# A change to a kernel

A Trainium2 kernel in raw Bass. Each change is traced through the code before it is run; then its result is given, and at the end why.

## The inputs

From the reference program:

~~~python
D_MODEL = 1024
BATCH = 1
SEQ = 256
DEPTH = 2
N_MIXERS = 2
HEAD_DIM = 64
N_HEADS = D_MODEL // HEAD_DIM
N_RWKV = (DEPTH + 1) // 2
N_MOBA = DEPTH // 2
DECAY_LORA = max(32, int(round(1.8 * D_MODEL ** 0.5 / 32)) * 32)
AAA_LORA = max(32, int(round(1.8 * D_MODEL ** 0.5 / 32)) * 32)
GATE_LORA = max(32, int(round(0.6 * D_MODEL ** 0.8 / 32)) * 32)
GN_EPS = HEAD_DIM * 1e-5
MOBA_BLOCK = 256
MOBA_TOPK = 3
Q_CHUNK = 128
ROPE_THETA = 10000.0
D_FF = -(-8 * D_MODEL // (3 * 256)) * 256
ALPHA = (2 * DEPTH) ** 0.25
BETA = (8 * DEPTH) ** -0.25
LN_EPS = 1e-5
DEPTH_2 = 1
N_MEM = 256
CONV_CH = D_MODEL
CONV_WIDTH = 31
N_HEADS_2 = 8
HEAD_DIM_2 = D_MODEL // N_HEADS_2
ATTN_W = N_HEADS_2 * HEAD_DIM_2
IDX_HEADS = 8
IDX_DIM = 64
TOPK_MAX = 256
Q_BLOCK = 128
X_HEADS = 4
X_HEAD_DIM = 128
X_W = X_HEADS * X_HEAD_DIM
D_FF_2 = 4 * D_MODEL
EPS = 1e-6
IN_SIZES = (CONV_CH, CONV_CH, ATTN_W, ATTN_W, ATTN_W, IDX_HEADS * IDX_DIM, IDX_DIM, IDX_HEADS, D_MODEL, D_MODEL)
def setup_inputs(seed=0):
    out = dict(first_inputs(seed))
    for name, value in second_inputs(seed + 1).items():
        if name != "x":
            out[name + "_2"] = value
    return out
def setup_inputs(seed=0):
    import zlib
    import numpy as np
    out = dict(_drawn_inputs(seed))
    spreads = {}
    factors = {'rwkv_w1': 5.401,
     'rwkv_w2': 5.311,
     'rwkv_a0': 4.056,
     'rwkv_k_k': 5.147,
     'rwkv_k_a': 3.688,
     'rwkv_gn_g': 3.933,
     'rwkv_gn_b': 6.626,
     'norm_mix_g_2': 3.373,
     'b_gate_2': 8.0,
     'conv_b_2': 3.853,
     'conv_ln_g_2': 7.099,
     'conv_ln_b_2': 7.965,
     'norm_x_g_2': 8.0,
     'norm_mem_g_2': 8.0,
     'norm_ffn_g_2': 9.617,
     'norm_final_g_2': 8.093}
    for name, (base, spread) in spreads.items():
        noise = np.random.default_rng([zlib.crc32(name.encode()), seed]).standard_normal(out[name].shape)
        drawn = base * np.exp(spread * noise) if base else spread * noise
        out[name] = __import__('jax').numpy.asarray(drawn.astype(out[name].dtype))
    for name, factor in factors.items():
        out[name] = (out[name] * factor).astype(out[name].dtype)
    return out
~~~

## The kernel

This version passes the check below. Parts that the changes do not touch are left out, as marked.

~~~python
from contextlib import ExitStack
import numpy as np
import concourse.bass as bass
from concourse import mybir
F32 = mybir.dt.float32
F32R = mybir.dt.float32r
ALU = mybir.AluOpType
ACT = mybir.ActivationFunctionType
AX = mybir.AxisListType.X
C = 1024
T = 256
KT = 8
# ... lines 13 to 18 left out
EPS = 1e-6
# ... lines 20 to 59 left out
class Own:
    def __init__(self, engine, sem):
        self.engine, self.sem, self.n = engine, sem, 0
# ... lines 63 to 65 left out
    def done(self):
        self.engine.wait_ge(self.sem, self.n)
NW = 3
NLOW = 4096 + 2 * NW * 2048
NPA = NLOW + 18080
# ... lines 71 to 77 stand in the diff
        if j < n:
            out += [f'f{f}{u}{j}' for u in units]
# ... lines 80 to 94 stand in the diff
SLOT, LANDED, BEFORE = {}, {}, {}
_held, _sum = {}, [0] * 5
for _i, _n in enumerate(RING):
# ... lines 98 to 100 left out
    LANDED[_n] = _sum[_k]
# ... lines 102 to 109 stand in the diff
def build(nc, a, out):
    ctx = ExitStack()
    with ctx:
# ... lines 113 to 115 left out
        Hb = ctx.enter_context(nc.sbuf_tensor("Hb", [128, 2048], F32))
        Sb = ctx.enter_context(nc.sbuf_tensor("Sb", [128, 2048], F32))
        Xb = ctx.enter_context(nc.sbuf_tensor("Xb", [128, 2048], F32))
        KX = ctx.enter_context(nc.sbuf_tensor("KX", [128, 4, 256], F32))
        VX = ctx.enter_context(nc.sbuf_tensor("VX", [128, 2, 512], F32))
        ST = ctx.enter_context(nc.sbuf_tensor("ST", [128, 512], F32))
        HV = ctx.enter_context(nc.sbuf_tensor("HV", [128, 32], F32))
        with nc.sbuf_tensor("PA", [128, NPA], F32) as PA:
# ... lines 124 to 128 left out
        with nc.sbuf_tensor("PF", [128, 2048], F32) as PF, nc.sbuf_tensor("HH", [128, 2, 512], F32R) as HH, \
                nc.sbuf_tensor("HL", [128, 2, 512], F32R) as HL:
            pass
        PH = ctx.enter_context(nc.sbuf_tensor("PH", [128, NPA - NLOW], F32))
        PS = [ctx.enter_context(nc.psum_tensor(f"PS{i}", [128, 512], F32)) for i in range(8)]
        def sem(n):
            return ctx.enter_context(nc.semaphore(n))
        s_vo, s_ao, s_go = sem("dve_own"), sem("act_own"), sem("pool_own")
        s_vec, s_x, s_mem, s_cst, s_p2, s_xres, s_out = (
            sem(n) for n in ("vec_in", "xT_in", "mem_in", "const_in", "w2a2_in", "x_in", "out_done"))
        s_ring = [sem(f"ring{i}_in") for i in range(5)]
        s_hi, s_lo, s_wdone = sem("w_hi"), sem("w_lo"), sem("w_used")
        s_mix, s_lora, s_low, s_vp, s_vv = (sem(n) for n in ("mixed", "lora_mm", "lora_out", "vproj_mm", "v_out"))
# ... lines 142 to 148 stand in the diff
        s_ou, s_yy, s_zero = sem("y_mm"), sem("y_out"), sem("zeroed")
        s_g1, s_g2, s_g3, s_g4, s_yn = (sem(n) for n in ("gn_centred", "gn_sq", "gn_var", "gn_std", "y_normed"))
        s_sq, s_rv, s_rsd, s_rr_, s_nv, s_na = (sem(n) for n in ("rms_sq", "rms_var", "rms_std", "rms_rstd", "rms_out0", "rms_out1"))
        s_tr, s_tca, s_tcv, s_th, s_tl = (sem(n) for n in ("chan_mm", "chan_act", "chan_dve", "act_hi", "act_lo"))
# ... lines 153 to 165 left out
        def cst(n):
            o, w = CST[n]
            return CB[:, o:o + w]
        def vec(n, k):
            i = VECS.index(n) * 8 + k
            return VB[:, i:i + 1]
        ident = cst('ident')
        def ring(name):
            n = SLOT[name]
            return RG[:, n, :] if n < 3 else PA[:, NPA - (n - 2) * 2048:NPA - (n - 3) * 2048]
# ... lines 176 to 182 stand in the diff
        for n_, w_ in W.items():
            FREED[n_] = (s_lo, w_ + 1)
        H = Hb[:, :].rearrange("p (t c) -> p t c", t=2)
        S1 = Sb[:, :].rearrange("p (t c) -> p t c", t=2)
# ... lines 187 to 196 left out
        YY = take(2048).rearrange("p (t c) -> p t c", t=2)
        SG = take(512).rearrange("p (m t) -> p m t", m=2)
        AR = take(4096).rearrange("p (m c s t) -> p m c s t", m=8, c=2, s=2)
        BE = take(2048).rearrange("p (m t) -> p m t", m=8)
        KA = take(2048).rearrange("p (m t) -> p m t", m=8)
# ... lines 202 to 208 left out
        TA = take(256)
# ... lines 210 to 216 stand in the diff
        take = area(PA, 0)
        AT = take(8192).rearrange("p (i s t) -> p i s t", i=16, s=4)
# ... lines 219 to 223 left out
        GT_ = PA[:, 12288:14336].rearrange("p (t c) -> p t c", t=2)
# ... lines 225 to 233 left out
        def prob(half, g, n):
            h = 8 * half + 4 * (g % 2) + n
            return g // 2, h, h // 2, slice(64 * (h % 2), 64 * (h % 2) + 64)
# ... lines 237 to 294 left out
        def wcols(M, c0, n, k0=0, kn=8):
            src = M[k0 * 128:(k0 + kn) * 128, c0:c0 + n].rearrange("(k p) n -> p k n", p=128)
            return (lambda r: r[:, 0:kn * n].rearrange("p (k n) -> p k n", k=kn)), src
        def sync_program(d):
            def piece(name, *parts):
                if BEFORE[name] is not None:
                    d.wait_ge(*FREED[BEFORE[name]])
                for dst, src in parts:
                    d.dma_start(dst(ring(name)), src).then_inc(s_ring[SLOT[name]], 16)
# ... lines 304 to 306 left out
            def ffn(f, n, units, w_in, w_down):
                for j in range(n + 1):
                    if j < n:
                        for u, un in enumerate(units):
                            piece(f'f{f}{un}{j}', wcols(w_in, u * 256 * n + 256 * j, 256))
                    if j >= 1:
                        piece(f'f{f}d{j - 1}', wcols(w_down, 0, 1024, 2 * (j - 1), 2))
# ... lines 314 to 321 left out
            piece('v10', wcols(W_V, 512, 512, 0, 4))
            d.dma_start(P2[0:64, 0:1024], a['w2']).then_inc(s_p2, 16)
# ... lines 324 to 348 stand in the diff
            piece('mv1s', wcols(M, 2048, 512, 4, 4))
            for j in range(4):
                if j == 3:
                    piece('mv2s', wcols(M, 2560, 512, 0, 4))
                    piece('mv3s', wcols(M, 2560, 512, 4, 4))
                piece(f'mq{j}', wcols(M, 256 * j, 256))
# ... lines 355 to 362 stand in the diff
                piece(f'ca{j}', wcols(M, 256 * j, 256))
                piece(f'cg{j}', wcols(M, 1024 + 256 * j, 256))
# ... lines 365 to 412 left out
        def tensor_program(e):
# ... lines 414 to 436 left out
            def token(names, banks, nk=8, ready=None):
                for kp, name in enumerate(names):
# ... lines 439 to 449 stand in the diff
                        e.wait_ge(s_ly, 2 * q + tt + 1)
                        if tt:
                            e.wait_ge(s_lx, q + 1)
                    else:
                        q = ('nmix', 'nx', 'nffn').index(name) + 1
                        e.wait_ge(*((s_nv, q + 1), (s_na, q + 1))[tt])
# ... lines 456 to 466 stand in the diff
                        for u, un in enumerate('gu' if gated else 'u'):
                            b = (2 * (j % 2) + u) if gated else j % 4
                            if gated and j >= 2:
                                e.wait_ge(*((s_fg, at + j - 1), (s_fx, at + j - 1))[u])
                            elif j >= 4:
                                e.wait_ge(s_fx, at + j - 3)
                            chan(f'f{f}{un}{j}', b, H_AT[ready] if (j, u) == (0, 0) else None)
                    if j >= 1:
# ... lines 475 to 480 stand in the diff
                                    c0 = m * 256 + tt * 128
# ... lines 482 to 543 left out
            for h in range(2):
                for kp in range(2):
                    name = f'v{h}{kp}'
                    e.wait_ge(*landed(name))
                    for tt in range(2):
                        for k in range(4):
                            kx = 4 * kp + k
                            if h == 0 and tt == 0:
                                mixed(3, kx)
                            t = e.matmul(PS[(0, 1, 2, 4)[2 * h + tt]][:, :], XM[1][:, kx, tt * 128:tt * 128 + 128],
# ... lines 554 to 565 stand in the diff
                for m in range(2):
# ... lines 567 to 570 left out
            def bonus(j):
# ... lines 572 to 584 stand in the diff
                for n, (name, i, slot, b) in enumerate(((f'k{j}', 4, 0, kb), (f'r{j}', 5, 1, rb))):
# ... lines 586 to 593 stand in the diff
                                mixed(i, k)
                            t = e.matmul(PS[b][:, m * 256:m * 256 + 256], v3(ring(name), 256)[:, k, m * 128:m * 128 + 128],
                                         XM[slot][:, k, :], start=k == 0, stop=k == 7)
# ... lines 597 to 641 stand in the diff
                        t = e.transpose(PS[b][:, m * 128:m * 128 + 128], src[:, 4 * half + m, 0:128], ident)
                    t.then_inc(s_tu, 1)
# ... lines 644 to 650 stand in the diff
                for n in range(4):
# ... lines 652 to 654 left out
            def invert_xz(half, l, g):
                bx, bz = 4 + (2 * g) % 4, 5 + (2 * g) % 4
                at = 24 * half + 4 * (l - 1) + g
# ... lines 658 to 696 left out
            def outputs(half, c):
                for gg in range(2):
# ... lines 699 to 702 left out
                    for n in range(4):
# ... lines 704 to 709 left out
                        if c == 1:
# ... lines 711 to 738 stand in the diff
                e.wait_ge(s_wt, 28 * half + 28)
# ... lines 740 to 762 left out
                if half == 0:
# ... lines 764 to 766 left out
                    form(1, 3, [6, 7, 2, 3])
# ... lines 768 to 776 stand in the diff
            def step():
# ... lines 778 to 781 left out
# ... lines 782 to 787 stand in the diff
# ... lines 788 to 818 left out
            for n in range(4):
# ... lines 820 to 827 left out
                for tt in range(2):
                    if tt and kp == 0:
                        step()
                    for k in range(4):
                        kx = 4 * kp + k
                        if tt == 0 and h == 0 and k % 2 == 0:
                            e.wait_ge(s_tl, H_AT['mo'] + kx // 2 + 1)
                        t = mm3(e, PS[4 + 2 * tt + h][:, :], act_kt(kx, tt), wsl(f'mo{n}', 512, k, 0, 512), kx == 0, kx == 7)
                    if tt:
# ... lines 837 to 844 stand in the diff
# ... lines 845 to 952 left out
        def scalar_program(s):
# ... lines 954 to 965 left out
            def chan_out(name, dst, banks):
                n = CHAN.index(name)
                g_, b_ = GAINS[name]
                for kp in range(5):
                    if kp in (0, 2):
                        s.wait_ge(s_tr, 4 * n + kp + 1)
                        for m in range(2):
                            k = 2 * kp + m
                            pv = PS[banks[kp]][:, m * 256:(m + 1) * 256]
                            if g_ is None:
                                t = s.activation(dst[:, k, :], pv, ACT.Copy, bias=0.0, scale=1.0)
# ... lines 977 to 983 stand in the diff
                        s.activation(AH[:, sl], Xb[:, sl], ACT.Copy, bias=0.0, scale=1.0).then_inc(s_th, 1)
            def rounded(src, chunks, scale=1.0):
                for c in chunks:
                    sl = slice(c * 512, c * 512 + 512)
                    s.activation(AH[:, sl], src[:, sl], ACT.Copy, bias=0.0, scale=scale).then_inc(s_th, 1)
            def sqrt_table():
                s.activation(ST[:, 4:5], cst('ones')[:, 0:1], ACT.Sqrt, bias=0.0, scale=1.0)
            def square(tt, h):
                sl = slice(h * 512, h * 512 + 512)
                o_ = ST[:, 2 * tt + h:2 * tt + h + 1]
                s.activation(S1[:, tt, sl], H[:, tt, sl], ACT.Square, bias=0.0, scale=1.0, accum_out=o_).then_inc(s_sq, 1)
            def rms_scaled(q):
                s.wait_ge(s_rv, q + 1)
# ... lines 997 to 1013 stand in the diff
                    if j < n:
                        first = f'f{f}{"g" if gated else "u"}{j}'
                        ahead(first)
                        piece_done(first)
                        s.activation(GTf[:, j % 2, :], PS[2 * (j % 2) if gated else j % 4][:, :], ACT.Silu if gated else ACT.Relu,
                                     bias=0.0, scale=1.0).then_inc(s_fg, 1)
                        if gated:
                            ahead(f'f{f}u{j}')
                        s.wait_ge(s_fx, at + j + 1)
                        if j >= 2:
                            piece_done(f'f{f}d{j - 2}')
                        s.activation(HH[:, j % 2, :], HTf[:, j % 2, :], ACT.Copy, bias=0.0, scale=1.0).then_inc(s_fhh, 1)
                    if j >= 1:
                        ahead(f'f{f}d{j - 1}', 1 if j == n else 2)
# ... lines 1028 to 1052 left out
            s.activation(TA[0:64, :], PS[6][0:64, 0:256], ACT.Copy, bias=0.0, scale=1.0).then_inc(s_low, 1)
            s.wait_ge(s_lora, 3)
            s.activation(SG[0:128, 0, :], PS[7][0:128, 0:256], ACT.Sigmoid, bias=0.0, scale=1.0).then_inc(s_low, 1)
# ... lines 1056 to 1072 stand in the diff
                if j >= 1:
# ... lines 1074 to 1083 left out
            for j in range(4):
# ... lines 1085 to 1104 left out
                s.activation(qq, PS[6][:, :], ACT.Sqrt, bias=0.0, scale=1.0).then_inc(s_nr, 1)
                s.wait_ge(s_kr, 2 * j + 2)
# ... lines 1107 to 1118 stand in the diff
                    s.activation(dst.rearrange("p m n -> p (m n)"), PS[n][:, :], ACT.Copy, bias=0.0, scale=1.0).then_inc(s_tua, 1)
# ... lines 1120 to 1142 left out
            def gn_square(n, c, half):
                s.wait_ge(s_g1, n)
                s.activation(SQ, YY[:, c, half * 512:half * 512 + 512], ACT.Square, bias=0.0, scale=1.0).then_inc(s_g2, 1)
            def gn_sqrt(n, c, half):
# ... lines 1147 to 1161 stand in the diff
                        gn_square(2, 1, 0)
# ... lines 1163 to 1189 left out
            ahead('wo1')
# ... lines 1191 to 1200 stand in the diff
                    s.wait_ge(s_rp, u - 1)
                s.activation(raw[u % 2], PS[4 + u % 4][:, :], ACT.Copy, bias=0.0, scale=1.0).then_inc(s_rw, 1)
# ... lines 1203 to 1232 left out
            ahead('mo2')
# ... lines 1234 to 1239 stand in the diff
            for tt, h in ((1, 0), (1, 1), (0, 0), (0, 1)):
# ... lines 1241 to 1350 left out
        def vector_program(v):
# ... lines 1352 to 1363 left out
            def chan_out(name, dst, banks):
                n = CHAN.index(name)
                g_, b_ = GAINS[name]
                for kp in range(5):
                    if kp in (1, 3):
                        v.wait_ge(s_tr, 4 * n + kp + 1)
                        for m in range(2):
# ... lines 1371 to 1374 left out
                            elif b_:
                                t = v.tensor_scalar(dst[:, k, :], pv, vec(g_, k), vec(b_, k), ALU.mult, ALU.add)
# ... lines 1377 to 1383 stand in the diff
                        v.tensor_tensor(AL[:, sl], Xb[:, sl], AH[:, sl].bitcast(F32), ALU.subtract).then_inc(s_tl, 1)
            def remainder(name, src, chunks, scale=1.0):
                for c in chunks:
                    sl = slice(c * 512, c * 512 + 512)
# ... lines 1388 to 1393 stand in the diff
                own_dve(v.tensor_tensor(ST[:, 6:8], s4[:, :, 0], s4[:, :, 1], ALU.add))
                own_dve.done()
                v.tensor_scalar(ST[:, 60:62], ST[:, 6:8], 1.0 / C, EPS, ALU.mult, ALU.add).then_inc(s_rv, 1)
                v.wait_ge(s_rsd, q + 1)
                v.reciprocal(ST[:, 60:62], ST[:, 60:62]).then_inc(s_rr_, 1)
                v.wait_ge(s_rr_, q + 1)
                v.tensor_scalar(S1[:, 0, :], H[:, 0, :], ST[:, 60:61], None, ALU.mult).then_inc(s_nv, 1)
# ... lines 1401 to 1442 left out
            def ffn(f, gated):
                n, at = FFN_N[f], FFN_AT[f]
                for j in range(n + 1):
                    if j < n:
                        first = f'f{f}{"g" if gated else "u"}{j}'
                        ahead(first)
                        if gated:
                            ahead(f'f{f}u{j}')
                        v.wait_ge(s_fg, at + j + 1)
                        piece_done(f'f{f}u{j}')
                        v.tensor_tensor(HTf[:, j % 2, :], GTf[:, j % 2, :], PS[2 * (j % 2) + 1 if gated else j % 4][:, :], ALU.mult).then_inc(s_fx, 1)
                        v.wait_ge(s_fhh, at + j + 1)
                        v.tensor_tensor(HL[:, j % 2, :], HTf[:, j % 2, :], HH[:, j % 2, :].bitcast(F32), ALU.subtract).then_inc(s_fhl, 1)
                    if j >= 1:
                        ahead(f'f{f}d{j - 1}', 1 if j == n else 2)
# ... lines 1458 to 1503 left out
            v.wait_ge(s_lora, 1)
# ... lines 1505 to 1517 stand in the diff
                own_dve(v.tensor_scalar(sg, sg, 0.5, 0.5, ALU.mult, ALU.add))
# ... lines 1519 to 1530 left out
            def bonus(j):
                cs_ = slice(256 * j, 256 * j + 256)
# ... lines 1533 to 1538 stand in the diff
                v.wait_ge(s_ee, j + 1)
                for m in range(2):
# ... lines 1541 to 1546 stand in the diff
                own_dve(v.tensor_scalar(qq, qq, 1e-12, None, ALU.max))
# ... lines 1548 to 1566 left out
                for m in range(2):
                    sl = slice(m * 256, m * 256 + 256)
# ... lines 1569 to 1578 stand in the diff
                own_dve(v.tensor_tensor(wv, v3(PS[g][:, :], 128), lvl(l), ALU.mult))
# ... lines 1580 to 1595 left out
            def group_norm(n, c, half, step):
# ... lines 1597 to 1618 left out
                if step == 6:
                    v.wait_ge(s_gtg, 1)
                    own_dve.done()
                    own_dve(v.tensor_tensor(Y, Y, GT_[:, c, half * 512:half * 512 + 512], ALU.mult))
# ... lines 1623 to 1636 stand in the diff
                if half == 0:
# ... lines 1638 to 1867 left out
                v.tensor_tensor(S1[:, tt, sl], S1[:, tt, sl], ring('nfin')[:, sl], ALU.mult).then_inc(s_fin, 1)
        def gpsimd_program(g):
            own_pool = Own(g, s_go)
            g.memset(cs[:, :, 0:1], 0.0).then_inc(s_zero, 1)
            for j in range(4):
                ARr = AR[:, 2 * j:2 * j + 2, :, 1, :].rearrange("p m c t -> p (m c) t")
                g.wait_ge(s_rs_, j + 1)
                g.tensor_tensor(ARr, v3(rS, 128), EB, ALU.mult).then_inc(s_gr, 1)
                g.wait_ge(s_ks, j + 1)
# ... lines 1877 to 1883 stand in the diff
            g.wait_ge(*landed('gn'))
# ... lines 1885 to 1891 left out
            g.tensor_tensor(WL[:, 0, :], ring('wo0'), WH[:, 0, :].bitcast(F32), ALU.subtract).then_inc(s_lo, 1)
# ... lines 1893 to 1936 left out
            g.tensor_tensor(S1[:, 1, 512:1024], S1[:, 1, 512:1024], ring('nfin')[:, 512:1024], ALU.mult).then_inc(s_fing, 1)
# ... lines 1938 to 1994 left out
~~~

## The check

Each version is built for the chip and then run in the instruction-level simulator with its race detector on. The run must end, and the outputs must be finite and agree with the reference within bounds. A version can fail by a data race, a semaphore race, a deadlock, NaN or inf, wrong values, a read of memory that it has not written, or a refusal by the build. The simulator fills memory that was never written with NaN and refuses most reads of bytes that still belong to an earlier tile.

## Change 1, to the kernel above

~~~diff
--- before.py
+++ after.py
@@ -71,7 +71,7 @@
 HVI = VECS.index('w0h') * 8
 HVG = VECS.index('bgc') * 8
 EARLY = ['lora', 'g1', 'v00', 'v01', 'v10', 'v11', 'k0', 'r0', 'k1', 'r1', 'k2', 'r2', 'k3', 'r3',
-         'mk0', 'mk1', 'mv0', 'mv1', 'g2', 'gn']
+         'g2', 'gn']
 def ffn_names(f, n, units):
     out = []
     for j in range(n + 1):
@@ -80,15 +80,16 @@
         if j >= 1:
             out.append(f'f{f}d{j - 1}')
     return out
-RING = (EARLY + ['wo0', 'wo1', 'wo2', 'wo3', 'ln0'] + ffn_names(0, 11, 'gu') + ['ln1']
+RING = (EARLY + ['wo0', 'wo1', 'wo2', 'wo3', 'mkA', 'ln0'] + ffn_names(0, 11, 'gu') + ['mkB', 'ln1']
         + ['mv0s', 'mv1s', 'mq0', 'mk0s', 'mq1', 'mk1s', 'mq2', 'mk2s', 'mv2s', 'mv3s', 'mq3', 'mk3s',
-           'mo0', 'mo1', 'mo2', 'mo3', 'ln2'] + ffn_names(1, 11, 'gu') + ['ln3']
+           'mo0', 'mo1', 'mo2', 'mo3', 'mvA', 'ln2'] + ffn_names(1, 11, 'gu') + ['mvB', 'ln3']
         + [f'c{u}{j}' for j in range(4) for u in 'ag'] + ['qi0', 'qi1', 'kiwi']
         + [f'q{j}' for j in range(4)] + [f'kk{j}' for j in range(4)] + ['va0', 'va1', 'vb0', 'vb1']
         + [f'gc{j}' for j in range(4)] + [f'ga{j}' for j in range(4)]
         + [f'ao{j}' for j in range(4)] + [f'co{j}' for j in range(4)] + [f'mx{j}' for j in range(4)]
         + ['xq0', 'xq1', 'xo0', 'xo1'] + ffn_names(2, 16, 'u') + ['nfin'])
-RAW = EARLY + ['ln0', 'ln1', 'ln2', 'ln3', 'kiwi', 'nfin']
+MEMW = ['mkA', 'mkB', 'mvA', 'mvB']
+RAW = EARLY + MEMW + ['ln0', 'ln1', 'ln2', 'ln3', 'kiwi', 'nfin']
 SPLIT = [n for n in RING if n not in RAW]
 W = {n: i for i, n in enumerate(SPLIT)}
 PARTS = {'lora': 2, 'g2': 2, 'gn': 2, 'ln0': 2, 'ln1': 2, 'ln2': 2, 'ln3': 2, 'kiwi': 2}
@@ -102,8 +103,8 @@
     _held[_k] = _n
 FFN_N, FFN_AT = [11, 11, 16], [0, 11, 22]
 H_AT = {'y': 0, 'ln0': 4, 'ln1': 8, 'mo': 12, 'ln2': 16, 'nmix': 20, 'ao': 24, 'co': 28, 'mx': 32, 'nx': 36, 'xo': 40, 'nffn': 42}
-CHAN = ['mem', 'y', 'ln0', 'ln1', 'ln2', 'nmix', 'nx', 'nffn']
-GAINS = {'mem': ('nmem', None), 'y': (None, None), 'ln0': ('mixg0', 'mixb0'), 'ln1': ('ffng0', 'ffnb0'),
+CHAN = ['y', 'ln0', 'ln1', 'ln2', 'nmix', 'nx', 'nffn']
+GAINS = {'y': (None, None), 'ln0': ('mixg0', 'mixb0'), 'ln1': ('ffng0', 'ffnb0'),
          'ln2': ('mixg1', 'mixb1'), 'nmix': ('nmix', None), 'nx': ('nx', None), 'nffn': ('nffn', None)}
 def v3(ap, n):
     return ap.rearrange("p (a n) -> p a n", n=n)
@@ -142,7 +143,7 @@
         s_kr, s_dz, s_dt, s_mid, s_ee = (sem(n) for n in ("kr_mm", "decay_mm", "decay_tanh", "decay_mid", "decay_exp"))
         s_kq, s_nm, s_nr, s_rs_, s_gr, s_gk = (sem(n) for n in ("k_sq", "k_norm_mm", "k_norm", "r_out", "r_decayed", "k_decayed"))
         s_ks, s_yp, s_bm, s_bv = (sem(n) for n in ("k_scaled", "rk_out", "bonus_mm", "bonus_out"))
-        s_mkv, s_mkvo = sem("mem_mm"), sem("mem_out")
+        s_mkv, s_mkvo, s_mt, s_mte = sem("mem_mm"), sem("mem_out"), sem("memT_mm"), sem("memT_out")
         s_at, s_fm, s_gt, s_gta, s_gtg = (sem(n) for n in ("form_out", "form_mm", "gate_mm", "gate_out", "gate_pool"))
         s_tu, s_tua, s_iw, s_wt, s_ix, s_xz = (sem(n) for n in ("turn_mm", "turn_out", "inv_w_mm", "inv_w", "inv_xz_mm", "inv_xz"))
         s_rh, s_rr, s_sv, s_sa, s_st, s_ss = (sem(n) for n in ("rhs_mm", "rhs", "solve_mm", "solved", "state_mm", "state"))
@@ -176,7 +177,7 @@
         def landed(name):
             return s_ring[SLOT[name]], LANDED[name]
         FREED = {'lora': (s_lora, 2), 'g1': (s_lora, 4), 'v00': (s_vp, 2), 'v01': (s_vp, 4), 'v10': (s_vp, 6), 'v11': (s_vp, 8),
-                 'mk0': (s_mkv, 1), 'mk1': (s_mkv, 2), 'mv0': (s_mkv, 4), 'mv1': (s_mkv, 6), 'g2': (s_gt, 4), 'gn': (s_gtg, 1),
+                 'mkA': (s_mkv, 2), 'mkB': (s_mkv, 4), 'mvA': (s_mkv, 6), 'mvB': (s_mkv, 8), 'g2': (s_gt, 4), 'gn': (s_gtg, 1),
                  'ln0': (s_lh, 1), 'ln1': (s_lh, 2), 'ln2': (s_lh, 3), 'ln3': (s_sq, 8), 'kiwi': (s_kim, 1)}
         for j in range(4):
             FREED[f'k{j}'], FREED[f'r{j}'] = (s_kr, 2 * j + 1), (s_kr, 2 * j + 2)
@@ -210,7 +211,11 @@
         cs = take(516).rearrange("p (a t) -> p a t", t=129)
         EE = take(516).rearrange("p (a t) -> p a t", t=129)
         EI, sg, aa0, aa1, kS, rS, kk, qq = (take(512) for _ in range(8))
-        MT = YY.rearrange("p t c -> p (t c)").rearrange("p (k t) -> p k t", k=8)
+        MEM = PA[:, NPA - 2048:NPA].rearrange("p (t c) -> p t c", t=2)
+        MT = PA[:, NPA - 4096:NPA - 2048].rearrange("p (k t) -> p k t", k=8)
+        MSQ = PA[:, NPA - 4096:NPA - 2048].rearrange("p (t c) -> p t c", t=2)
+        MEM_OUT = [KX[:, u, :] for u in range(4)] + [VX[:, u % 2, 256 * (u // 2):256 * (u // 2) + 256] for u in range(4)]
+        MEM_AT = [PS[3][:, 0:256], PS[4][:, 0:256]] * 3 + [PS[3][:, 0:256], PS[3][:, 256:512]]
         w2v, a2v = P2[0:64, 0:1024], P2[0:64, 1024:2048]
         mid, nmid, em = ST[:, 32:36], ST[:, 36:40], ST[:, 40:44]
         EA, EB = EE[:, :, 0:128], EE[:, :, 1:129]
@@ -324,25 +329,24 @@
             d.dma_start(P2[0:64, 1024:2048], a['a2']).then_inc(s_p2, 16)
             piece('v11', wcols(W_V, 512, 512, 4, 4))
             piece('k0', wcols(W_K, 0, 256))
-            d.dma_start(H, a['mem'].rearrange("(t p) c -> p t c", p=128)).then_inc(s_mem, 16)
             d.dma_start(CB[:, :], a['cst']).then_inc(s_cst, 16)
             piece('r0', wcols(W_R, 0, 256))
             for j in range(1, 4):
                 piece(f'k{j}', wcols(W_K, 256 * j, 256))
                 piece(f'r{j}', wcols(W_R, 256 * j, 256))
-            piece('mk0', wcols(a['wx_kv'], 0, 256))
-            piece('mk1', wcols(a['wx_kv'], 256, 256))
-            piece('mv0', wcols(a['wx_kv'], 512, 512, 0, 4))
-            piece('mv1', wcols(a['wx_kv'], 512, 512, 4, 4))
             piece('g2', (lambda r: r[:, 0:1024], a['g2'][0:128, :]), (lambda r: r[0:32, 1024:2048], a['g2'][128:160, :]))
             gains('gn', a['gn_g'], a['gn_b'])
+            d.wait_ge(s_kr, 8)
+            d.dma_start(MEM, a['mem'].rearrange("(t p) c -> p t c", p=128)).then_inc(s_mem, 16)
             for n in range(3):
                 piece(f'wo{n}', wcols(a['w_o'], 512 * (n // 2), 512, 4 * (n % 2), 4))
             d.wait_ge(s_sv, 8)
             d.dma_start(H, a['x'].rearrange("(t p) c -> p t c", p=128)).then_inc(s_xres, 16)
             piece('wo3', wcols(a['w_o'], 512, 512, 4, 4))
+            piece('mkA', wcols(a['wx_kv'], 0, 256))
             gains('ln0', a['lnmg'][0:1, :], a['lnmb'][0:1, :])
             ffn(0, 11, 'gu', a['ffn_w_in'][0], a['ffn_w_down'][0])
+            piece('mkB', wcols(a['wx_kv'], 256, 256))
             gains('ln1', a['lnfg'][0:1, :], a['lnfb'][0:1, :])
             M = a['moba_w_qkv']
             piece('mv0s', wcols(M, 2048, 512, 0, 4))
@@ -355,8 +359,10 @@
                 piece(f'mk{j}s', wcols(M, 1024 + 256 * j, 256))
             for n in range(4):
                 piece(f'mo{n}', wcols(a['moba_w_o'], 512 * (n % 2), 512, 4 * (n // 2), 4))
+            piece('mvA', wcols(a['wx_kv'], 512, 256))
             gains('ln2', a['lnmg'][1:2, :], a['lnmb'][1:2, :])
             ffn(1, 11, 'gu', a['ffn_w_in'][1], a['ffn_w_down'][1])
+            piece('mvB', wcols(a['wx_kv'], 768, 256))
             gains('ln3', a['lnfg'][1:2, :], a['lnfb'][1:2, :])
             M = a['w_in2']
             for j in range(4):
@@ -439,11 +445,28 @@
                     split_ready(name)
                     for tt in range(2):
                         token_piece(name, banks[tt], tt, kp, nk, ready if tt == 0 else None)
+            MEM_BEFORE = {'ln0': 1, 'ln1': 3, 'ln2': 5, 'nmix': 8}
+            def mem_unit(u):
+                name = MEMW[u // 2]
+                wv = v3(ring(name), 256)
+                e.wait_ge(*landed(name))
+                for k in range(8):
+                    if u < 4:
+                        t = e.matmul(MEM_AT[u], wv[:, k, u % 2 * 128:u % 2 * 128 + 128], MT[:, k, :], start=k == 0, stop=k == 7)
+                    else:
+                        t = e.matmul(MEM_AT[u], MT[:, k, u % 2 * 128:u % 2 * 128 + 128], wv[:, k, :], start=k == 0, stop=k == 7)
+                t.then_inc(s_mkv, 1)
+            def memory_turn():
+                for tt in range(2):
+                    e.wait_ge(*((s_nv, 1), (s_na, 1))[tt])
+                    for k in range(8):
+                        o_ = PS[4 + k // 2][:, (2 * (k % 2) + tt) * 128:(2 * (k % 2) + tt + 1) * 128]
+                        t = e.transpose(o_, MEM[:, tt, k * 128:(k + 1) * 128], ident)
+                        if tt and k % 2:
+                            t.then_inc(s_mt, 1)
             def to_chan(name, src, banks):
                 for tt in range(2):
-                    if name == 'mem':
-                        e.wait_ge(*((s_nv, 1), (s_na, 1))[tt])
-                    elif name == 'y':
+                    if name == 'y':
                         e.wait_ge(s_yn, (3, 4)[tt])
                     elif name in ('ln0', 'ln1', 'ln2'):
                         q = int(name[2])
@@ -456,11 +479,13 @@
                     for k in range(8):
                         if (name, tt, k) == ('y', 0, 4):
                             e.wait_ge(s_yy, 8)
+                        if tt == 0 and k == 6 and name in MEM_BEFORE:
+                            e.wait_ge(s_mkvo, MEM_BEFORE[name])
                         o_ = PS[banks[k // 2]][:, (2 * (k % 2) + tt) * 128:(2 * (k % 2) + tt + 1) * 128]
                         t = e.transpose(o_, src[:, tt, k * 128:(k + 1) * 128], ident)
                         if tt and k % 2:
                             t.then_inc(s_tr, 1)
-            def ffn(f, gated, ready):
+            def ffn(f, gated, ready, mem_units=8):
                 n, at = FFN_N[f], FFN_AT[f]
                 for j in range(n + 1):
                     if j < n:
@@ -475,6 +500,8 @@
                         name = f'f{f}d{j - 1}'
                         split_ready(name)
                         e.wait_ge(s_fhl, at + j)
+                        if j == 1:
+                            e.wait_ge(s_mkvo, mem_units)
                         for tt in range(2):
                             for h in range(2):
                                 for m in range(2):
@@ -554,12 +581,10 @@
                                          v3(ring(name), 512)[:, k, :], start=kx == 0, stop=kx == 7)
                         t.then_inc(s_vp, 1)
             e.wait_ge(s_cst, 16)
-            e.wait_ge(s_low, 4)
-            to_chan('mem', S1, [5, 6, 7, 3])
             def decay(j):
                 if j == 0:
                     e.wait_ge(s_p2, 32)
-                    e.wait_ge(s_tca, 1)
+                    e.wait_ge(s_low, 4)
                     e.wait_ge(s_vv, 4)
                 else:
                     e.wait_ge(s_dt, j)
@@ -572,13 +597,21 @@
                 e.wait_ge(s_yp, j + 1)
                 if j:
                     e.wait_ge(s_bv, j)
-                else:
-                    e.wait_ge(s_tca, 2)
                 for m in range(2):
                     for tt in range(2):
                         t = e.matmul(PS[7][:, tt * 256 + m * 128:tt * 256 + m * 128 + 128],
                                      rS[:, m * 256 + tt * 128:m * 256 + tt * 128 + 128], cst('bones'), start=True, stop=True)
                 t.then_inc(s_bm, 1)
+            def form(half, g, banks):
+                for n in range(4):
+                    c, h, m, pp = prob(half, g, n)
+                    b = banks[n % len(banks)]
+                    at = 16 * half + 4 * g + n
+                    rhs = AR[pp, m, c, :, :].rearrange("p s t -> p (s t)")
+                    if n >= len(banks) or (half == 0 and g):
+                        e.wait_ge(s_at, at - len(banks) + 1)
+                    e.matmul(PS[b][:, 0:256], BE[pp, m, c * 128:c * 128 + 128], rhs, start=True, stop=True)
+                    e.matmul(PS[b][:, 256:512], KA[pp, m, c * 128:c * 128 + 128], rhs, start=True, stop=True).then_inc(s_fm, 1)
             decay(0)
             for j in range(4):
                 kb, rb = 2 * (j % 2), 2 * (j % 2) + 1
@@ -586,8 +619,6 @@
                     e.wait_ge(*landed(name))
                     if j >= 2:
                         e.wait_ge(*((s_kq, j - 1), (s_rs_, j - 1))[n])
-                    elif (j, n) == (1, 1):
-                        e.wait_ge(s_tcv, 2)
                     for m in range(2):
                         for k in range(8):
                             if j == 0 and m == 0:
@@ -597,45 +628,18 @@
                     t.then_inc(s_kr, 1)
                 if j < 3:
                     decay(j + 1)
+                else:
+                    e.wait_ge(s_rs_, 3)
+                    e.wait_ge(s_gk, 2)
+                    e.wait_ge(s_dt, 4)
+                    for g in range(4):
+                        form(0, g, [0, 1, 4, 5])
                 e.wait_ge(s_kq, j + 1)
                 if j:
                     e.wait_ge(s_nr, j)
-                else:
-                    e.wait_ge(s_tcv, 1)
                 e.matmul(PS[6][:, :], cst('bones'), qq, start=True, stop=True).then_inc(s_nm, 1)
                 if j:
                     bonus(j - 1)
-            e.wait_ge(s_tca, 2)
-            e.wait_ge(s_tcv, 2)
-            for j in range(2):
-                name = f'mk{j}'
-                e.wait_ge(*landed(name))
-                for m in range(2):
-                    for k in range(8):
-                        t = e.matmul(PS[j][:, m * 256:(m + 1) * 256], v3(ring(name), 256)[:, k, m * 128:(m + 1) * 128],
-                                     MT[:, k, :], start=k == 0, stop=k == 7)
-                t.then_inc(s_mkv, 1)
-            e.wait_ge(s_dt, 4)
-            for kp in range(2):
-                name = f'mv{kp}'
-                e.wait_ge(*landed(name))
-                for tt in range(2):
-                    for k in range(4):
-                        kx = 4 * kp + k
-                        t = e.matmul(PS[4 + tt][:, :], MT[:, kx, tt * 128:tt * 128 + 128], v3(ring(name), 512)[:, k, :],
-                                     start=kx == 0, stop=kx == 7)
-                    t.then_inc(s_mkv, 1)
-            bonus(3)
-            def form(half, g, banks):
-                for n in range(4):
-                    c, h, m, pp = prob(half, g, n)
-                    b = banks[n % len(banks)]
-                    at = 16 * half + 4 * g + n
-                    rhs = AR[pp, m, c, :, :].rearrange("p s t -> p (s t)")
-                    if n >= len(banks):
-                        e.wait_ge(s_at, at - len(banks) + 1)
-                    e.matmul(PS[b][:, 0:256], BE[pp, m, c * 128:c * 128 + 128], rhs, start=True, stop=True)
-                    e.matmul(PS[b][:, 256:512], KA[pp, m, c * 128:c * 128 + 128], rhs, start=True, stop=True).then_inc(s_fm, 1)
             def turned(half, banks):
                 for src, b in ((BE, banks[0]), (KA, banks[1])):
                     for m in range(4):
@@ -644,7 +648,7 @@
             def invert_w(half, l, g):
                 if l == 0:
                     e.wait_ge(s_at, (26, 26, 31, 32)[g] if half else 4 * g + 4)
-                    if g < 2 and half == 0:
+                    if half == 0:
                         e.wait_ge(s_tua, 2)
                 else:
                     e.wait_ge(s_xz, 24 * half + 4 * (l - 2) + g + 1) if l > 1 else e.wait_ge(s_wt, 28 * half + g + 1)
@@ -711,28 +715,28 @@
                             t = e.matmul(PS[b][:, ns], AR[:, m, 1, 1, :], SS[:, m - 4 * half, :, :].rearrange("p e n -> p (e n)"),
                                          start=False, stop=True)
                     t.then_inc(s_ou, 1)
-            e.wait_ge(s_gk, 4)
-            e.wait_ge(s_mkvo, 4)
-            form(0, 0, [0, 1, 2, 3])
-            e.wait_ge(s_bv, 4)
-            form(0, 1, [4, 5, 6, 7])
             e.wait_ge(*landed('g2'))
             for tt in range(2):
                 for h in range(2):
-                    b = 4 + 2 * tt + h
-                    e.wait_ge(s_at, 5 + 2 * tt + h)
+                    b = (4, 5, 6, 3)[2 * tt + h]
+                    if (tt, h) == (0, 0):
+                        e.wait_ge(s_at, 16)
+                    if tt:
+                        e.wait_ge(*((s_nr, 4), (s_rs_, 4))[h])
                     e.matmul(PS[b][:, :], SG[:, 0, tt * 128:tt * 128 + 128], ring('g2')[:, h * 512:h * 512 + 512], start=True, stop=False)
                     e.matmul(PS[b][:, :], SG[0:32, 1, tt * 128:tt * 128 + 128], ring('g2')[0:32, 1024 + h * 512:1536 + h * 512],
                              start=False, stop=True).then_inc(s_gt, 1)
-            form(0, 2, [0, 1, 2, 3])
-            e.wait_ge(s_gta, 4)
-            form(0, 3, [4, 5, 6, 7])
-            e.wait_ge(s_at, 10)
+            bonus(3)
+            e.wait_ge(s_gk, 4)
             turned(0, [0, 1])
             for half in range(2):
                 for l in range(7):
                     for g in range(4):
                         invert_w(half, l, g)
+                    if (half, l) == (1, 0):
+                        memory_turn()
+                    if (half, l) == (1, 1):
+                        e.wait_ge(s_mte, 4)
                     if l:
                         for g in range(4):
                             invert_xz(half, l, g)
@@ -768,9 +772,13 @@
             to_chan('y', YY, [0, 1, 2, 3])
             token(('wo0', 'wo1'), (4, 6), ready=H_AT['y'])
             token(('wo2', 'wo3'), (5, 7))
+            mem_unit(0)
             to_chan('ln0', S1, [0, 1, 2, 3])
-            ffn(0, True, 'ln0')
+            mem_unit(1)
+            ffn(0, True, 'ln0', 2)
+            mem_unit(2)
             to_chan('ln1', S1, [0, 1, 2, 3])
+            mem_unit(3)
             def rope_turn(u):
                 e.wait_ge(s_rw, u + 1)
                 e.matmul(PS[4 + u % 4][:, :], cst('perm'), raw[u % 2], start=True, stop=True).then_inc(s_pm, 1)
@@ -782,6 +790,7 @@
                 heads += 1
             heads = 0
             token(('mv0s', 'mv1s'), (0, 1), ready=H_AT['ln1'])
+            e.wait_ge(s_mkvo, 4)
             for j in range(4):
                 if j == 3:
                     split_ready('mv2s')
@@ -837,8 +846,12 @@
                         t.then_inc(s_wdone, 1)
                     elif kp:
                         t.then_inc(s_ho, 1)
+            mem_unit(4)
             to_chan('ln2', S1, [0, 1, 2, 3])
-            ffn(1, True, 'ln2')
+            mem_unit(5)
+            ffn(1, True, 'ln2', 6)
+            mem_unit(6)
+            mem_unit(7)
             to_chan('nmix', S1, [0, 1, 2, 3])
             for j in range(4):
                 if j >= 2:
@@ -977,7 +990,7 @@
                             else:
                                 t = s.activation(dst[:, k, :], pv, ACT.Identity, bias=vec(b_, k) if b_ else 0.0, scale=vec(g_, k))
                         t.then_inc(s_tca, 1)
-                    if kp and name != 'mem':
+                    if kp:
                         c = kp - 1
                         s.wait_ge(s_tcv if c % 2 else s_tca, 2 * n + c // 2 + 1)
                         sl = slice(c * 512, c * 512 + 512)
@@ -997,17 +1010,23 @@
                 s.activation(ST[:, 60:62], ST[:, 60:62], ACT.Sqrt, bias=0.0, scale=1.0).then_inc(s_rsd, 1)
                 s.wait_ge(s_rr_, q + 1)
                 s.activation(S1[:, 1, :], H[:, 1, :], ACT.Copy, bias=0.0, scale=ST[:, 61:62]).then_inc(s_na, 1)
+            def mem_out(u):
+                s.wait_ge(s_mkv, u + 1)
+                s.activation(MEM_OUT[u], MEM_AT[u], ACT.Copy, bias=0.0, scale=1.0).then_inc(s_mkvo, 1)
             def layer_norm(q):
                 sqrt_table()
                 for tt in range(2):
                     s.wait_ge(s_lv, 2 * q + tt + 1)
                     s.activation(ST[:, 2 + tt:3 + tt], ST[:, 2 + tt:3 + tt], ACT.Sqrt, bias=0.0, scale=1.0).then_inc(s_ls, 1)
                     if (q, tt) == (3, 1):
+                        mem_out(7)
                         break
                     s.wait_ge(s_ln_, 2 * q + tt + 1)
                     cut = 1024 if tt == 0 else 512
                     s.activation(S1[:, tt, 0:cut], S1[:, tt, 0:cut], ACT.Identity, bias=ST[:, 60 + tt:61 + tt],
                                  scale=ST[:, 2 + tt:3 + tt]).then_inc(s_ly, 1)
+                    if tt == 0:
+                        mem_out(2 * q)
             def ffn(f, gated):
                 n, at = FFN_N[f], FFN_AT[f]
                 for j in range(n + 1):
@@ -1056,17 +1075,10 @@
             s.wait_ge(s_lora, 4)
             s.activation(SG[0:32, 1, :], PS[3][0:32, 0:256], ACT.Sigmoid, bias=0.0, scale=1.0).then_inc(s_low, 1)
             s.wait_ge(s_cst, 16)
-            sqrt_table()
-            s.wait_ge(s_mem, 16)
-            for tt in range(2):
-                for h in range(2):
-                    square(tt, h)
-            rms_scaled(0)
             for h in range(2):
                 for tt in range(2):
                     s.wait_ge(s_vp, 4 * h + tt + 3)
                     s.activation(VV[:, tt, h * 512:h * 512 + 512], PS[(0, 1, 2, 4)[2 * h + tt]][:, :], ACT.Copy, bias=0.0, scale=1.0).then_inc(s_vv, 1)
-            chan_out('mem', MT, [5, 6, 7, 3])
             def decay(j):
                 aa = (aa0, aa1)[j % 2]
                 s.wait_ge(s_dz, j + 1)
@@ -1107,12 +1119,6 @@
                 if j:
                     s.wait_ge(s_bm, j)
                 s.activation(rS, PS[rb][:, :], ACT.Copy, bias=0.0, scale=1.0).then_inc(s_rs_, 1)
-            for j in range(2):
-                s.wait_ge(s_mkv, j + 1)
-                s.activation(KX[:, 2 * j:2 * j + 2, :].rearrange("p m t -> p (m t)"), PS[j][:, :], ACT.Copy, bias=0.0, scale=1.0).then_inc(s_mkvo, 1)
-            for tt in range(2):
-                s.wait_ge(s_mkv, 5 + tt)
-                s.activation(VX[:, tt, :], PS[4 + tt][:, :], ACT.Copy, bias=0.0, scale=1.0).then_inc(s_mkvo, 1)
             def turned(half):
                 for n, dst in enumerate((BT, KTt)):
                     s.wait_ge(s_tu, 2 * half + n + 1)
@@ -1147,15 +1153,35 @@
                 va_ = ST[:, 136 + 16 * (2 * c + half):144 + 16 * (2 * c + half)]
                 s.wait_ge(s_g3, n)
                 s.activation(va_, va_, ACT.Sqrt, bias=0.0, scale=1.0).then_inc(s_g4, 1)
+            s.wait_ge(s_bm, 4)
+            s.wait_ge(s_gk, 4)
             for tt in range(2):
                 for h in range(2):
                     s.wait_ge(s_gt, 2 * tt + h + 1)
-                    s.activation(GT_[:, tt, h * 512:h * 512 + 512], PS[4 + 2 * tt + h][:, :], ACT.Copy, bias=0.0, scale=1.0).then_inc(s_gta, 1)
+                    s.activation(GT_[:, tt, h * 512:h * 512 + 512], PS[(4, 5, 6, 3)[2 * tt + h]][:, :], ACT.Copy, bias=0.0, scale=1.0).then_inc(s_gta, 1)
             turned(0)
+            s.wait_ge(s_mem, 16)
+            for tt in range(2):
+                for h in range(2):
+                    sl = slice(h * 512, h * 512 + 512)
+                    s.activation(MSQ[:, tt, sl], MEM[:, tt, sl], ACT.Square, bias=0.0, scale=1.0,
+                                 accum_out=ST[:, 2 * tt + h:2 * tt + h + 1]).then_inc(s_sq, 1)
             for half in range(2):
                 for l in range(7):
+                    if (half, l) == (0, 3):
+                        s.wait_ge(s_rv, 1)
+                        s.activation(ST[:, 60:62], ST[:, 60:62], ACT.Sqrt, bias=0.0, scale=1.0).then_inc(s_rsd, 1)
+                    if (half, l) == (0, 5):
+                        s.wait_ge(s_rr_, 1)
+                        s.activation(MEM[:, 1, :], MEM[:, 1, :], ACT.Copy, bias=0.0, scale=ST[:, 61:62]).then_inc(s_na, 1)
                     if half == 1 and l == 0:
                         gn_square(1, 0, 0)
+                        for kp in range(4):
+                            s.wait_ge(s_mt, kp + 1)
+                            for m in range(2):
+                                t = s.activation(MT[:, 2 * kp + m, :], PS[4 + kp][:, m * 256:(m + 1) * 256], ACT.Copy,
+                                                 bias=0.0, scale=vec('nmem', 2 * kp + m))
+                            t.then_inc(s_mte, 1)
                     if half == 1 and l == 1:
                         gn_sqrt(1, 0, 0)
                     if half == 1 and l == 2:
@@ -1191,10 +1217,12 @@
             ahead('ln0', 1)
             layer_norm(0)
             chan_out('ln0', XT, [0, 1, 2, 3])
+            mem_out(1)
             ffn(0, True)
             ahead('ln1', 1)
             layer_norm(1)
             chan_out('ln1', XT, [0, 1, 2, 3])
+            mem_out(3)
             def rope_raw(u, name):
                 piece_done(name)
                 if u >= 2:
@@ -1234,6 +1262,7 @@
             ahead('ln2', 1)
             layer_norm(2)
             chan_out('ln2', XT, [0, 1, 2, 3])
+            mem_out(5)
             ffn(1, True)
             ahead('ln3', 1)
             layer_norm(3)
@@ -1377,7 +1406,7 @@
                             else:
                                 t = v.tensor_scalar(dst[:, k, :], pv, vec(g_, k), None, ALU.mult)
                         t.then_inc(s_tcv, 1)
-                    if kp and name != 'mem':
+                    if kp:
                         c = kp - 1
                         sl = slice(c * 512, c * 512 + 512)
                         v.wait_ge(s_th, H_AT[name] + c + 1)
@@ -1388,6 +1417,17 @@
                     v.wait_ge(s_th, H_AT[name] + c + 1)
                     v.scalar_tensor_tensor(out=AL[:, sl], in0=src[:, sl], scalar=scale, in1=AH[:, sl].bitcast(F32),
                                            op0=ALU.mult, op1=ALU.subtract).then_inc(s_tl, 1)
+            def mem_var():
+                s4 = ST[:, 0:4].rearrange("p (t h) -> p t h", h=2)
+                v.wait_ge(s_sq, 4)
+                own_dve(v.tensor_tensor(ST[:, 6:8], s4[:, :, 0], s4[:, :, 1], ALU.add))
+                own_dve.done()
+                v.tensor_scalar(ST[:, 60:62], ST[:, 6:8], 1.0 / C, EPS, ALU.mult, ALU.add).then_inc(s_rv, 1)
+            def mem_scaled():
+                v.wait_ge(s_rsd, 1)
+                v.reciprocal(ST[:, 60:62], ST[:, 60:62]).then_inc(s_rr_, 1)
+                v.wait_ge(s_rr_, 1)
+                v.tensor_scalar(MEM[:, 0, :], MEM[:, 0, :], ST[:, 60:61], None, ALU.mult).then_inc(s_nv, 1)
             def rms_scaled(q):
                 s4 = ST[:, 0:4].rearrange("p (t h) -> p t h", h=2)
                 v.wait_ge(s_sq, 4 * q + 4)
@@ -1505,13 +1545,11 @@
             mix(2, 5)
             v.wait_ge(s_lora, 2)
             mix(3, 3)
-            rms_scaled(0)
             v.wait_ge(s_lora, 4)
             mix(4, 2)
             v.wait_ge(s_vp, 8)
             mix(5, 0)
             v.wait_ge(s_cst, 16)
-            chan_out('mem', MT, [5, 6, 7, 3])
             def decay(j):
                 aa = (aa0, aa1)[j % 2]
                 v.wait_ge(s_dt, j + 1)
@@ -1533,6 +1571,10 @@
                 v.wait_ge(s_bm, j + 1)
                 v.wait_ge(s_vv, 4)
                 v.tensor_tensor(BV[:, :, cs_], PS[7][:, :].rearrange("p (t c) -> p t c", t=2), VV[:, :, cs_], ALU.mult).then_inc(s_bv, 1)
+            def formed(half, g, banks):
+                for n in range(4):
+                    v.wait_ge(s_fm, 16 * half + 4 * g + n + 1)
+                    v.tensor_tensor(AT[:, 4 * g + n, :, :].rearrange("p s t -> p (s t)"), PS[banks[n % len(banks)]][:, :], cst('atm'), ALU.mult).then_inc(s_at, 1)
             decay(0)
             for j in range(4):
                 aa = (aa0, aa1)[j % 2]
@@ -1541,6 +1583,9 @@
                     v.tensor_tensor(DX[:, 2 * j + m:2 * j + m + 1], EE[:, 2 * m, 128:129], em[:, 2 * m + 1:2 * m + 2], ALU.mult)
                 if j < 3:
                     decay(j + 1)
+                if j == 3:
+                    for g in range(4):
+                        formed(0, g, [0, 1, 4, 5])
                 if j:
                     bonus(j - 1)
                 v.wait_ge(s_nr, j + 1)
@@ -1569,10 +1614,6 @@
                     t = v.scalar_tensor_tensor(out=rS[:, sl], in0=rS[:, sl], scalar=vec('r_k', 2 * j + m), in1=kS[:, sl], op0=ALU.mult, op1=ALU.mult)
                 t.then_inc(s_yp, 1)
             bonus(3)
-            def formed(half, g, banks):
-                for n in range(4):
-                    v.wait_ge(s_fm, 16 * half + 4 * g + n + 1)
-                    v.tensor_tensor(AT[:, 4 * g + n, :, :].rearrange("p s t -> p (s t)"), PS[banks[n % len(banks)]][:, :], cst('atm'), ALU.mult).then_inc(s_at, 1)
             def inverse_w(half, l, g):
                 wv = v3((Zi if l == 0 else Wi)[:, g, :], 128)
                 v.wait_ge(s_iw, 28 * half + 4 * l + g + 1)
@@ -1623,14 +1664,14 @@
                 if step == 7:
                     own_dve.done()
                     v.tensor_tensor(Y, Y, BV[:, c, half * 512:half * 512 + 512], ALU.add).then_inc(s_yn, 1)
-            formed(0, 0, [0, 1, 2, 3])
-            formed(0, 1, [4, 5, 6, 7])
-            formed(0, 2, [0, 1, 2, 3])
-            formed(0, 3, [4, 5, 6, 7])
             for half in range(2):
                 for l in range(7):
                     for g in range(4):
                         inverse_w(half, l, g)
+                        if (half, l, g) == (0, 2, 3):
+                            mem_var()
+                        if (half, l, g) == (0, 3, 3):
+                            mem_scaled()
                         if half == 1 and l < 4:
                             group_norm(1 + l // 2, l // 2, 0, 4 * (l % 2) + g)
                 state(half)
@@ -1877,7 +1918,7 @@
                 g.tensor_tensor(KA[:, 2 * j:2 * j + 2, :].rearrange("p m t -> p (m t)"), kS, EI, ALU.mult).then_inc(s_gk, 1)
             g.wait_ge(s_gk, 4)
             g.wait_ge(s_bv, 4)
-            g.wait_ge(s_mkvo, 4)
+            g.wait_ge(s_rs_, 4)
             g.memset(SS, 0.0).then_inc(s_zero, 1)
             gn = ring('gn')
             g_, b_ = (gn[:, i * 1024:i * 1024 + 1024].unsqueeze(1).broadcast_to([128, 2, 1024]) for i in range(2))
~~~

### Trace

1. Hunks in order.
- RING drops mk0..mv1 from EARLY and adds mkA, mkB, mvA, mvB (RAW). CHAN and GAINS lose 'mem'.
- New semaphores s_mt and s_mte. FREED gains mkA..mvB at s_mkv 2, 4, 6, 8.
- MEM, MT and MSQ alias the ring slot 3 and 4 areas. MEM_OUT and MEM_AT (PS3/PS4) are new.
- Sync: the mem DMA moves behind `d.wait_ge(s_kr, 8)`; four pieces move.
- Tensor: mem_unit, memory_turn, MEM_BEFORE and `mem_units` are added. form(0,*) moves into j == 3 on banks 0, 1, 4, 5. Gate banks become 4, 5, 6, 3, and bonus(3) follows them.
- Scalar: mem_out, MSQ squares, the root, the MEM scale and the MT copies.
- Vector: mem_var, mem_scaled, and formed(0,*) at j == 3.
- Pool: the memset of SS waits s_rs_ 4 instead of s_mkvo 4.

2. Are the ring areas free for MEM? `ring` gives slot 3 as PA[NPA-2048:NPA] and slot 4 as the 2048 below. The slot choice (lines 98 to 100) is left out. If EARLY cycles over five, r3 (index 13) is in slot 3, g2 (14) in slot 4 and gn (15) in slot 0. r3 is freed at s_kr 8, which the mem DMA waits for. MSQ, in slot 4, is written by ACT after s_gt 4, when g2 has been read. This is consistent as far as printed. Later phases' layouts over these columns are left out.

3. Memory statistics. The ACT squares wait s_mem 16 and bring s_sq to 4. mem_var waits 4 and raises s_rv to 1 after inverse_w(0,2,3). ACT waits s_rv 1 at (0,3), and vector's mem_scaled waits s_rsd 1 after (0,3,3). ACT waits s_rr_ 1 at (0,5). ACT's part of l=2 precedes its s_rv wait, so no cycle forms. Later rms calls use q+1 with q from 1, so the counts of s_sq, s_rv, s_nv and s_na are unchanged.

4. memory_turn at (1,0). It waits s_nv 1 and s_na 1 and writes PS4..PS7. form(1,3) used 6 and 7; invert_w(1,0,3) waits s_at 32, so those reads are finished. The last half-0 readers of PS4 and PS5 stand in lines left out. ACT drains after s_mt 1..4; gn_square before it needs only s_g1 1, which vector supplies after l=0 groups. The wait for s_mte 4 stands before invert_xz(1,1), which reuses 4..7. MT overwrites MSQ on ACT itself, after ACT's wait for s_rv 1, which vector raises behind its wait for s_sq 4. No deadlock.

5. Early forms. At j=3 banks 0 and 1 held k2 and r2: s_kq 3 was waited in j=2, and s_rs_ 3 is waited now. Banks 4 and 5 are covered by s_dt 4. For g=1, n=0 (at=4) the wait is s_at 1; the last (at=15) waits 12. Operands are heads 0..7, so m 0..3, from j=0 and 1. s_gk 2 covers KA and the pool half of AR. bonus(1), already passed, waited s_yp 2, the end of vector's j=1 work, so BE and the other AR half are covered by DVE's FIFO. AT at PA[0:8192] is written after s_fm, hence after the k3/r3 matmuls on PE. Whether vector scratch lies under it is in left-out lines.

6. Gate banks. PS4 and PS5 follow s_at 16, PS6 follows s_nr 4, and PS3 (r3) follows s_rs_ 4. ACT's r3 copy needs s_bm 3, issued by bonus(2) earlier on PE. ACT waits s_bm 4 before emptying the gates; bonus(3) comes after the gate matmuls and waits s_yp 4 and s_bv 3, so there is no cycle. turned(0) on 0 and 1 follows s_at 16. invert_w for all g waits s_tua 2, after ACT's gate copies. PS7 is next written after s_wt, behind vector's bonus(3).

7. Removed waits. decay(0) now waits s_low 4 and s_vv 4; no memory transposes occupy 5, 6, 7, 3, so the s_tca/s_tcv waits can go. Both chan_out take n from the same shorter CHAN, and PE calls to_chan in its order, so 4*n and 2*n agree. Pool's s_rs_ 4 implies s_kr 8, with s_bv 4 and s_gk 4 beside it.

8. Pieces. With a three-slot ring mkA, ln0, f0g0, f0u0: f0u0 waits s_mkv 2, made by mem_unit(1) before ffn(0). mkB's follower mv1s waits 4, made by mem_unit(3) before token. mvB's waits 8, made by mem_unit(7) before ca0 is used. Columns are 0, 256, 512, 768; units 4..7 write VX as (0,lo), (1,lo), (0,hi), (1,hi). Shapes and values agree.

9. Banks for units 0..5. Unit 0 is in PS3, and to_chan('ln0') waits s_mkvo 1 at k == 6, before bank 3. Unit 1 is in PS4, and ffn waits s_mkvo 2 before the first down matmul. Units 2 and 3: waits for 3 and 4. Units 4 and 5: 5 and 6. ffn's last PS3 use is j=9, read by s_fx and covered by the later s_fhl wait. Each crossing is guarded.

10. Units 6 and 7. `MEM_AT` ends `[PS[3][:, 0:256], PS[3][:, 256:512]]`. PE runs `mem_unit(6)` then `mem_unit(7)` with no wait between except mvB landed, already met. Unit 6 raises s_mkv to 7. ACT in layer_norm(3), tt=0, runs mem_out(6): `s.wait_ge(s_mkv, u + 1)` is s_mkv 7, then it reads PS3[0:256]. Meanwhile unit 7 writes PS3[256:512]. Does anything order them? ACT waits for 7, not 8, and PE waits for no s_mkvo. The s_mkvo 8 wait in to_chan('nmix') comes after unit 7. So an ACT read and a PE write of one bank, all quadrants, are unordered. The Trainium skill's PSUM page says disjoint columns in the same bank and quadrant still collide, and that guards go by bank.

11. Can timing keep them apart? Unit 6 starts as ffn(1) ends; ACT arrives after the residual, statistics and a 1024-column Identity. Unit 7 takes eight 256-column fp32 matmuls, microseconds long, starting after unit 6. The two durations are comparable, and no line excludes overlap.

12. Weighing. The restructuring closes in counts, slots and deadlock order. The one open place is PS3 shared by units 6 and 7: bytes are disjoint, so values would come out right if only bytes count, but the bank is unguarded. A checker that goes by bytes would pass it. The forecast is a PSUM bank conflict at mem_out(6) against mem_unit(7), held with moderate confidence, with the left-out layout lines as the remaining doubt.

Verdict before the run: it fails with a data race (chance of passing: 45 in 100).

### Result

The version failed with a data race.

~~~text
PsumBankConflict: PSUM bank conflict (core 0): Activation READ(PS3) and the earlier PE WRITE(PS3) both use PSUM bank 3, partitions 0-31, and nothing orders them: the earlier instruction is PE instruction #4660 and engine Activation is only synchronized with PE instructions through #4652.
Prior Instruction I-9687 :  PE Matmult out=[dt.float32@PS3_set+256:[[512, 128], [1, 256]]] in=[dt.float32@RG_set+1792:[[6144, 128], [1, 256]], dt.float32@PA_set+32288:[[34464, 128], [1, 128]]] start_tensor_calc=False stop_tensor_calc=True tile_size=(128, 128) tile_position=(0, 0)  update:S[mem_mm]++1
Current Instruction I-3274 : ACT Activation wait:S[mem_mm]>=7 out=[dt.float32@VX_set+256:[[1024, 128], [1, 256]]] in=[dt.float32@PS3_set:[[512, 128], [1, 256]], 0, 1, 0] func=ActivationFunctionType.Copy  update:S[mem_out]++1
~~~

## Trying a fix

Step 10 found this fault. PE #4660 is the last of the eight matmuls of `mem_unit(7)`, writing `PS3` from column 256; #4652 ends `mem_unit(6)`. The `mem_out(6)` wait, `S[mem_mm]>=7`, reaches only #4652, so it must count unit 7 as well.

~~~diff
--- before.py
+++ after.py
@@ -1012,5 +1012,5 @@
                 s.activation(S1[:, 1, :], H[:, 1, :], ACT.Copy, bias=0.0, scale=ST[:, 61:62]).then_inc(s_na, 1)
             def mem_out(u):
-                s.wait_ge(s_mkv, u + 1)
+                s.wait_ge(s_mkv, 8 if u == 6 else u + 1)
                 s.activation(MEM_OUT[u], MEM_AT[u], ACT.Copy, bias=0.0, scale=1.0).then_inc(s_mkvo, 1)
             def layer_norm(q):
~~~

With 8 counted, both halves of `PS3` are written before ACT reads either, and `to_chan('nmix')` still waits `s_mkvo` 8 before bank 3 is reused. PE issues unit 7 right after unit 6 and both need only `mvB`, so no cycle forms. Units 0 to 5 each have their bank to themselves until a guarded reuse. No count or space total changes. The remaining risk is a later fault, such as `MT` against a left-out layout, that this stop hid. Chance of passing: 85 in 100.

The patched version passed the check.

The run confirms that counting unit 7 in the wait of `mem_out(6)` ends the conflict and causes no deadlock; the patched version was not run on a chip. The patch cures the fault. It gives up the overlap of unit 6's copy with unit 7's matmuls. No other printed place needs mending: `mem_out(7)` already waits for 8. The forecast's risk of a hidden later fault did not come about.

## Why change 1 failed

The deciding rule is in the message and in the Trainium skill's PSUM page: two engines in one bank and quadrant must be ordered, even at disjoint columns. That page says an overlap on the chip raises `PSUM_COLLISION` with mostly wrong read data. Whether these two overlap in time was not run, but nothing prevented it.

Before the change, the two halves of a key bank, `PS[j]`, shared one `s_mkv` increment, placed after the second half, and the value halves used separate banks, `PS[4 + tt]`.

The trace in hindsight. The forecast was right, and by the real cause. Step 10 decided it, and it holds.

The result settles step 12's doubt about a checker that goes by bytes: this one goes by bank and partitions. The patched version passes with the rest of the change in place, so the simulator accepts the early forms, the gate banks, the MEM aliases and the piece order.

Steps 2, 4, 5 and 8 leaned on left-out lines: the slot choice, earlier readers of PS4 and PS5, the scratch under AT, and where `s_g1` rises. Step 11's "The two durations are comparable" was a guess; no run shows it.

To carry over. When a change puts two successive matmul outputs in disjoint columns of one PSUM bank, on the same quadrants, and another engine drains the first on its own count, check that the drain waits for the second group, or that the second group waits for the drain. Disjoint columns do not order them.
